# A change to a kernel

A Trainium2 kernel in raw Bass. Each change is traced through the code before it is run; then its result is given, and at the end why.

## The inputs

From the reference program:

~~~python
D_MODEL = 1024
BATCH = 1
SEQ = 1024
DEPTH = 1
N_MIXERS = 2
N_HGRN_LAYERS = (DEPTH + N_MIXERS - 1) // N_MIXERS
N_ATTN_LAYERS = (DEPTH - 1 + N_MIXERS - 1) // N_MIXERS
HGRN_HEAD_DIM = 128
HGRN_HEADS = D_MODEL // HGRN_HEAD_DIM
HGRN_CHUNK = 64
ATTN_HEADS = 16
ATTN_HEAD_DIM = D_MODEL // ATTN_HEADS
DILATED_GROUPS = ((128, 1), (512, 4), (2048, 16))
N_GROUPS = len(DILATED_GROUPS)
ATTN_BLOCK = 128
MLP_HIDDEN = 4 * D_MODEL
NORM_EPS = 1e-6
MIX_WIDTH = D_MODEL
CONV_WIDTH = MIX_WIDTH // 2
CONV_GROUPS = 8
CONV_K = 3
RET_WIDTH = MIX_WIDTH - CONV_WIDTH
RET_HEADS = 4
RET_HEAD_DIM = RET_WIDTH // RET_HEADS
RET_CHUNK = 128
ROPE_BASE = 10000.0
D_FF = 4 * D_MODEL
IN_COLS = 3 * CONV_WIDTH + 4 * RET_WIDTH
_drawn_inputs = setup_inputs
def setup_inputs(seed=0):
    out = dict(first_inputs(seed))
    for name, value in second_inputs(seed + 1).items():
        if name != "x":
            out[name + "_2"] = value
    return out
def setup_inputs(seed=0):
    import zlib
    import numpy as np
    out = dict(_drawn_inputs(seed))
    spreads = {}
    factors = {'hgrn_out_norm': 3.254, 'ret_norm_g_2': 3.215, 'norm_mlp': 2.721, 'conv_norm_g_2': 2.883}
    for name, (base, spread) in spreads.items():
        noise = np.random.default_rng([zlib.crc32(name.encode()), seed]).standard_normal(out[name].shape)
        drawn = base * np.exp(spread * noise) if base else spread * noise
        out[name] = __import__('jax').numpy.asarray(drawn.astype(out[name].dtype))
    for name, factor in factors.items():
        out[name] = (out[name] * factor).astype(out[name].dtype)
    return out
~~~

## The kernel

This version passes the check below. Parts that the changes do not touch are left out, as marked.

~~~python
from contextlib import ExitStack
import numpy as np
import concourse.bass as bass
from concourse import mybir
ALU = mybir.AluOpType
ACT = mybir.ActivationFunctionType
F32 = mybir.dt.float32
F32R = mybir.dt.float32r
U8 = mybir.dt.uint8
P = 128
D = 1024
S = 1024
KT = D // P
HALF = 512
NH = S // HALF
BLK = 128
NB = S // BLK
# ... lines 18 to 50 left out
HG_ORDER = ("v", "L7", "L0", "k", "L1", "kv", "L2", "T", "L3", "o", "L4", "L5", "L6", "back")
HG_NEWER = ("L0", "L1", "L2", "L3", "L4", "L5", "L6")
HG_OLDER = tuple(x for x in HG_ORDER if x not in HG_NEWER)
RET_ORDER = ("v", "kv", "o", "scores", "back", "k")
# ... lines 55 to 70 left out
        first = T_HGRN if n == 1 else T_HGRN2 + len(HG_ORDER) * (n - 2)
# ... lines 72 to 74 left out
    at = RET_ORDER.index(name)
# ... lines 76 to 87 left out
    n, stride, first = step
# ... lines 89 to 94 left out
    n, stride, first = step
# ... lines 96 to 98 left out
def build(nc, stream, x_t, gains, conv_w, lower_bound, head_rows, head_scalars, rope, ident_in, ones_in, masks_in, x_park, op_park, out_t):
    with ExitStack() as ctx:
        cursor = [(nc.sbuf_base + 63) // 64 * 64]
        def place(name, shape, dtype=F32, at=None):
            size = int(np.prod(shape[1:])) * (1 if dtype == U8 else 4)
            if at is None:
                at = cursor[0]
                cursor[0] += (size + 31) // 32 * 32
            return nc.alloc_sbuf_tensor_at(name, shape, dtype, offset=at)
# ... lines 108 to 113 left out
        KB = 1024
        at_x, at_r0, at_r1 = room(32 * KB), room(88 * KB), room(64 * KB)
        x_res = place("x_res", [P, KT, S], at=at_x)
        x_in = place("x_in", [P, KT, S], at=at_x)
        hi = [place(f"operand{r}_hi", [P, KT, S], F32R, at=a) for r, a in enumerate((at_r0, at_r1))]
        lo = [place(f"operand{r}_lo", [P, KT, S], F32R, at=a + 32 * KB) for r, a in enumerate((at_r0, at_r1))]
# ... lines 120 to 126 left out
        sq_sum = place("sq_sum", [P, NH, HALF], at=at_sum)
        g_in = place("g_in", [P, NH, HALF], at=at_sum)
        conv_u = place("conv_u", [P, S + 2], at=at_sum)
        at_work = at_r0 + 64 * KB
        work = place("work", [P, 4, HALF], at=at_work)
# ... lines 132 to 135 left out
        sig = place("sig", [P, NH, HALF], at=at_sig)
        sq_sum_g = place("sq_sum_g", [P, NH, HALF], at=at_inv)
# ... lines 138 to 162 left out
        op_hi = [place(f"wino{n}_hi", [P, 2, HALF], F32R, at=at_r1 + n * 8 * KB) for n in range(7)]
        op_lo = [place(f"wino{n}_lo", [P, 2, HALF], F32R, at=at_r1 + n * 8 * KB + 4 * KB) for n in range(7)]
        op_raw = [place(f"wino{n}", [P, 2, HALF], at=at_r1 + n * 8 * KB + 4 * KB) for n in range(7)]
        stage = place("stage", [P, 4, HALF], at=at_r1 + 56 * KB)
# ... lines 167 to 173 left out
        at_xop = [at_r0 + n * KB for n in (0, 8, 32, 40, 64, 72, 80)]
        xop_hi = [place(f"xop{n}_hi", [P, 2, HALF], F32R, at=at_xop[n]) for n in range(7)]
        xop_lo = [place(f"xop{n}_lo", [P, 2, HALF], F32R, at=at_xop[n] + 4 * KB) for n in range(7)]
        xop_raw = [place(f"xop{n}", [P, 2, HALF], at=at_xop[n] + 4 * KB) for n in range(7)]
        y_hi, y_lo = [None] * 7, [None] * 7
        for op, m, half in ((B11, 4, 0), (T1, 4, 1), (B21, 6, 0), (B22, 6, 1)):
            y_hi[op] = hi[0][:, m:m + 2, half * HALF:(half + 1) * HALF]
            y_lo[op] = lo[0][:, m:m + 2, half * HALF:(half + 1) * HALF]
        swapped = [place(f"swapped{n}", [P, 2, 2, HALF], F32R, at=at_x + n * 8 * KB) for n in range(len(SWAPPED))]
        for n, op in enumerate(SWAPPED):
            y_hi[op], y_lo[op] = swapped[n][:, 0], swapped[n][:, 1]
        y_raw = [None] * 8
        for n, op in enumerate((B11, B12, B21, T1)):
            y_raw[op] = place(f"y_raw{n}", [P, 2, HALF], at=at_r1 + (32 + 4 * n) * KB)
        for n, op in enumerate(SWAPPED):
            y_raw[op] = place(f"swapped_raw{n}", [P, 2, HALF], at=at_x + n * 8 * KB + 4 * KB)
        x_sq = place("x_sq", [P, NH, HALF], at=at_xop[T4])
# ... lines 191 to 196 stand in the diff
        r_k_t = place("ret_k_t", [P, NB, P], at=a + 4 * KB)
        r_v = place("ret_v", [P, NB, P], at=a + 8 * KB)
        r_state = place("ret_state", [P, NB, P], at=a + 12 * KB)
        a = at_r1 + 32 * KB
        r_q = place("ret_q", [P, S], at=a)
        r_k = place("ret_k", [P, S], at=a + 4 * KB)
        r_cos = place("ret_cos", [P, S], at=a + 8 * KB)
        r_sin = place("ret_sin", [P, S], at=a + 12 * KB)
        r_qx = place("ret_q_xi", [P, S], at=a + 16 * KB)
        r_v_t = place("ret_v_t", [P, S], at=a + 20 * KB)
# ... lines 207 to 209 left out
        prod_ps = ctx.enter_context(nc.psum_tensor("prod_ps", [P, 4, HALF], F32))
# ... lines 211 to 221 left out
        prod = sem("prod")
# ... lines 223 to 259 left out
        sq_ready = sem("sq_ready")
        norm_sum = sem("norm_sum")
# ... lines 262 to 284 left out
        banks = [prod_ps[:, n] for n in range(4)] + [side_ps[:, 0, 0:HALF], side_ps[:, 0, HALF:S]]
# ... lines 286 to 291 left out
        def plain_h(m):
            return [plain_raw[:, m + n % 2, (n // 2) * HALF:(n // 2 + 1) * HALF] for n in range(4)]
        Y_ORDER = SWAPPED + (T1,)
        PLAIN_ORDER = [piece for m in range(0, KT, 2) for piece in ((m, 0), (m + 1, 1), (m, 1), (m + 1, 0))]
        H_ORDER = (B11, T1, T2, B21, B22, T3, T4)
        def square_home(m, half):
            if m < X_WINO:
                return x_sq[:, half]
            if m < KT - 1:
                return x_raw[:, m + 1, half * HALF:(half + 1) * HALF]
            return stage[:, 0] if half else last_sq[:]
        early_product = side_ps[:, 0, HALF:S]
# ... lines 304 to 311 left out
        def _(sp):
# ... lines 313 to 323 left out
            def load_x(half, k):
                tok = slice(half * HALF, (half + 1) * HALF)
# ... lines 326 to 342 left out
            def two(n):
                return x_res[:, 2 * n:2 * n + 2]
# ... lines 345 to 348 left out
            def mlp(u_before, u0, index):
# ... lines 350 to 353 left out
                def fetch_behind(g, r, u, n):
                    if n < 2:
                        sp.wait_ge(up_prod, at(g, 14, 7 * (first_up + r) + (3, 5)[n]))
                    else:
                        sp.wait_ge(prod, at(g, 16, 2 * (u0 + u) + 4))
# ... lines 359 to 403 left out
            for k in range(KT):
# ... lines 405 to 407 left out
                sp.dma_start(x_res[:, k], x_t[k]).then_inc(x_again[k], 16)
# ... lines 409 to 411 left out
            for half in range(NH):
                for k in range(KT):
                    tok = slice(half * HALF, (half + 1) * HALF)
                    sp.wait_ge(final_tile, half * KT + k + 1)
                    sp.dma_start(out_t[k, :, tok], x_res[:, k, tok]).then_inc(stored, 16)
            sp.wait_ge(stored, 16 * NH * KT)
        @block.gpsimd
        def _(pool):
            def split_unit(u, slot, slot_free=None):
# ... lines 421 to 423 left out
                elif not (isinstance(u, int) and u < 2):
                    pool.wait_ge(prod, u * 2 - 2)
                pool.sem_inc(high_begun, 1)
# ... lines 427 to 433 left out
            def split_after_late_start(u, slot, seen):
# ... lines 435 to 441 left out
                pool.wait_ge(prod, u * 2 - 2)
# ... lines 443 to 450 left out
            def split_pair(u, slot, q):
# ... lines 452 to 464 left out
                pool.sem_inc(high_made, 1)
            def split_upper(u, r):
                pool.wait_ge(w_landed[1], u * 8 + 8)
                pool.wait_ge(prod, u * 2 - 2)
                pool.sem_inc(high_begun, 1)
# ... lines 470 to 481 left out
            def split_both(u, q):
# ... lines 483 to 499 left out
                for slot in range(2):
                    low(a22_lo[slot][:], w_raw[:, slot, 6:8], more_hi[slot][:, 4:6], 7 + slot).then_inc(w_split, 1)
                    pool.sem_inc(high_made, 1)
            def split_mlp(u0, index):
# ... lines 504 to 524 left out
                def add_gained(m):
                    pool.wait_ge(sq_ready, 32 + 4 * m + 4)
# ... lines 527 to 536 left out
                pool.sem_inc(w_split, PAIRS)
                pool.sem_inc(high_made, PAIRS)
                for slot in range(2):
                    pool.sem_inc(w_landed[slot], 16 * PAIRS // 2)
# ... lines 541 to 571 left out
        def _(pe):
# ... lines 573 to 577 left out
            def tiles(slot, half, region, ks, count=None, into=None):
                into = prod_ps[:, 2 * slot + half] if into is None else into
                act = slice(half * HALF, (half + 1) * HALF)
                for k in ks:
                    if count is not None:
                        pe.wait_ge(*count(k, half))
                    w_h, w_l = w_hi[:, slot, k], w_lo[:, slot, k]
                    a_h, a_l = hi[region][:, k, act], lo[region][:, k, act]
                    nc.tensor.matmul(into, w_h, a_h, start=(k == 0), stop=False)
                    nc.tensor.matmul(into, w_h, a_l, start=False, stop=False)
                    last = nc.tensor.matmul(into, w_l, a_h, start=False, stop=(k == KT - 1))
                return last
            def product(u, slot, half, region, count=None, mid=None):
                begin(u, slot, half)
                tiles(slot, half, region, range(KT // 2), count)
                if mid is not None:
                    mid()
                tiles(slot, half, region, range(KT // 2, KT), count).then_inc(prod, 1)
            def by_tile_then_half(ready, before):
                return lambda k, half: (ready, before + (2 * k + half + 1))
            def late_start(u, region, count, after):
                for b in range(4):
                    begin(u + b // 2, b // 2, b % 2)
                    last = tiles(b // 2, b % 2, region, range(KT - 1), count)
# ... lines 602 to 605 left out
                for b in range(4):
                    tiles(b // 2, b % 2, region, [KT - 1], count).then_inc(prod, 1)
            def units(u0, pairs, region, first=0):
                with pe.Fori(first, pairs) as j:
                    for slot in range(2):
                        for half in range(NH):
                            product(j * 2 + (u0 + slot), slot, half, region)
# ... lines 613 to 652 left out
            flat_sum = sq_sum[:].rearrange("p h t -> p (h t)")
            flat_sum_g = sq_sum_g[:].rearrange("p h t -> p (h t)")
            def norm_sums(t, count, total=flat_sum, chunks=range(NB)):
                all_taken(t)
                pe.wait_ge(norm_sum, count)
                sums(t % 2, total, chunks=chunks)
# ... lines 659 to 662 left out
            def stage_start(u, region, count, t_norm, sums_count, roots):
                product(u, 0, 0, region, count)
                norm_sums(t_norm, sums_count)
                product(u, 0, 1, region, count)
                norm_spread(t_norm + 1, roots)
                product(u + 1, 1, 0, region)
                product(u + 1, 1, 1, region)
            def hgrn_iteration(n, par, mid_start=False):
# ... lines 671 to 703 left out
                def chunk_kv():
                    if older:
                        taken_from(hgrn_step(n, "v"))
                        taken_from(hgrn_step(n, "k"))
                        blocks_128(pair_free(hgrn_step(n, "kv")), lambda c: h_k_t[:, c], lambda c: h_v[:, c], NB - 1)
# ... lines 709 to 734 left out
                for j, (uu, slot, half) in enumerate(slots):
                    if mid_start and j < 5:
                        continue
                    product(uu, slot, half, 0, mid=mids[j])
# ... lines 739 to 743 left out
            for _ in range(WARM_PRODUCTS):
                nc.tensor.matmul(prod_ps[:, 3], sig[:, 0, 0:P], sig[:, 0], start=True, stop=True)
            def tiles_as_split(u, count):
                for k in range(KT):
                    if k % 2 == 0 and k < 6:
                        pe.wait_ge(first_split[u], k // 2 + 1)
                    elif k == 6:
                        pe.wait_ge(w_split, u + 1)
                    last = tiles(u, 0, 0, [k], count)
                return last
            tiles_as_split(0, x_count).then_inc(prod, 1)
            tiles_as_split(1, None)
            tiles(0, 1, 0, range(KT), x_count).then_inc(prod, 1)
            tiles(1, 1, 0, range(KT)).then_inc(prod, 2)
            pe.wait_ge(w_split, 3)
            tiles(0, 0, 0, range(KT // 2), into=early_product)
            pe.wait_ge(tables_in, 16 * 3)
            norm_sums(T_NORM0, 1)
            tiles(0, 0, 0, range(KT // 2, KT - 1), into=early_product)
            norm_spread(T_NORM0 + 1, 1)
            tiles(0, 0, 0, [KT - 1], into=early_product).then_inc(prod, 1)
# ... lines 765 to 782 left out
            def wino(into, slot, which, operand, first):
                for kk in range(2):
                    w_h, w_l = weight(slot, which, kk)
                    a_h, a_l = operand[0][:, kk], operand[1][:, kk]
                    nc.tensor.matmul(into, w_h, a_h, start=first and kk == 0, stop=False, skip_group_check=not first)
                    nc.tensor.matmul(into, w_h, a_l, start=False, stop=False, skip_group_check=not first)
                    mm = nc.tensor.matmul(into, w_l, a_h, start=False, stop=kk == 1, skip_group_check=not first)
# ... lines 790 to 793 left out
            def end_sums(half):
                t = T_NORM4 + 2 * half
                (pair_free if half else all_taken)(t)
                pe.wait_ge(norm_sum, 6 + half)
# ... lines 798 to 804 left out
            def last_down(u, h_count, order):
                def piece(n, ks, count=None):
                    m, half = order[n]
                    act = slice(half * HALF, (half + 1) * HALF)
                    into = prod_ps[:, 2 * (m % 2) + half]
                    for k in ks:
                        if count is not None:
                            pe.wait_ge(*count(k, half))
                        at_w = 4 * (m % 2) + k
                        w_h, w_l = w_hi[:, m // 2 % 2, at_w], w_lo[:, m // 2 % 2, at_w]
                        a_h, a_l = hi[1][:, k, act], lo[1][:, k, act]
                        nc.tensor.matmul(into, w_h, a_h, start=k == 0, stop=False)
                        nc.tensor.matmul(into, w_h, a_l, start=False, stop=False)
                        mm = nc.tensor.matmul(into, w_l, a_h, start=False, stop=k == WINO - 1)
                    return mm
                def bank_of(n):
                    m, half = order[n]
                    return m % 2, half
                def whole(n):
                    m, half = order[n]
                    pe.wait_ge(w_split, u + m // 2 + 1)
                    ahead = [p for p in range(n) if bank_of(p) == bank_of(n)][-1]
                    pe.wait_ge(evac, 2 * u + ahead + 1)
                    piece(n, range(WINO)).then_inc(prod, 1)
                pe.wait_ge(w_split, u + 1)
                pe.wait_ge(evac, 2 * u - 4)
                for n in (0, 2, 3):
# ... lines 832 to 841 stand in the diff
                    for n in range(13, 16):
                        whole(n)
                    return
                end_sums(0)
                whole(13)
                end_spread(0)
                whole(14)
                whole(15)
                end_sums(1)
                end_spread(1)
            def mlp(u0, index, before, h_before, t_norm, count, roots):
# ... lines 853 to 872 left out
                def pairs(g):
                    for p in range(PAIRS):
# ... lines 875 to 905 left out
                        wino(bank_a[p % 2], slot, S3, h_op[T3], False).then_inc(prod, 2)
                def upper(into, i, half, first, start, mid=None):
                    act = slice(half * HALF, (half + 1) * HALF)
                    for kk in range(KT - X_WINO):
# ... lines 910 to 912 left out
                        if kk == 2 and mid is not None:
                            mid()
# ... lines 915 to 917 left out
                        nc.tensor.matmul(into, w_h, a_h, start=not more, stop=False, skip_group_check=not first)
                        nc.tensor.matmul(into, w_h, a_l, start=False, stop=False, skip_group_check=not first)
                        mm = nc.tensor.matmul(into, w_l, a_h, start=False, stop=kk == KT - X_WINO - 1,
# ... lines 921 to 924 left out
                def first_up_pair(u, into, after_p3, after_p7):
                    b_u, b_v, b_w, b_z = into
# ... lines 927 to 950 left out
                    wino(b_u, 0, A22, x_op[T4], False).then_inc(prod, 2)
                    upper(b_v, 0, 1, False, True).then_inc(up_prod, 1)
                    upper(b_u, 1, 0, False, True).then_inc(prod, 2)
                def up_pair(g, r, q, u, into, both_split=True, new=False, behind_down=False, fetched=False, in_last=None):
                    b_u, b_v, b_w = into[:3]
                    u += u0
                    def half(bank, slot, which, op, first, part, y_wait=None):
# ... lines 958 to 962 left out
                        if slot and y_wait is not None:
                            if new:
                                pe.wait_ge(y_ready, 4 * index + (2, 1, 3, 4)[y_wait])
                            elif fetched and y_wait:
                                pe.wait_ge(op_back[y_wait - 1], at(g, 16, 16 * (first_group + 1)))
                        return wino(bank, slot, which, (x_op, y_op)[slot][op], first and slot == 0)
                    def both(*product, y_wait=None):
                        half(bank, 0, *product)
                        return half(bank, 1, *product, y_wait=y_wait)
# ... lines 972 to 997 left out
                    half(b_u, 0, A22, T4, False, None).then_inc(prod, 2)
# ... lines 999 to 1001 left out
                    half(b_u, 1, A22, T4, False, None, 3).then_inc(prod, 2)
# ... lines 1003 to 1006 left out
                first_up_pair(u0, near_banks, lambda: norm_sums(t_norm, count), lambda: norm_spread(t_norm + 1, roots))
# ... lines 1008 to 1012 left out
                def h_count(k, half):
                    return h_ready, h_before + PLAIN_ORDER.index((k, half)) + 1
                last_down(u, h_count, LAST_ORDER if index else TILE_ORDER)
            mlp(U_MLP1, 0, 32, 0, T_NORM1, 2, HEADS1 + 2)
            def ret_old(n, name):
                pair = all_taken(ret_step(n, name))
                if name == "v":
                    pe.wait_ge(v_t_ready, n + 1)
                    turn(pair, r_v_t)
                elif name == "kv":
                    blocks_128(pair, lambda c: r_k_t[:, c], lambda c: r_v[:, c], NB - 1)
                elif name == "o":
                    pe.wait_ge(states_ready, n + (HEADS1 + 1))
                    outputs(pair, r_v, r_s, r_state, r_qx)
                else:
                    pe.wait_ge(o_normed, n + (HEADS1 + 1))
                    turn(pair, o_keep)
# ... lines 1030 to 1038 left out
            def both_sums(half):
                pe.wait_ge(norm_sum, 3 + half)
                if half:
                    pe.wait_ge(gained_added, KT)
                for n, total in enumerate((flat_sum, flat_sum_g)):
                    if half == 0:
                        pair_free(T_NORM2 + n)
                    sums((T_NORM2 + n) % 2, total, chunks=half_chunks(half), finished=half == 1)
            def both_norms():
                pe.wait_ge(rms_paired, 1)
                norm_spread(T_NORM2 + 2, HEADS1 + 3, 1)
                spread((T_NORM2 + 3) % 2)
            def ret_iteration(n, par, first=False):
                u = n * 3 + U_IN2
                s0, s1 = par, 1 - par
                def old(name):
# ... lines 1055 to 1066 stand in the diff
                product(u + 2, s0, 0, 0)
                if not first:
                    ret_new(n, "scores")
                product(u + 2, s0, 1, 0, mid=None if first else lambda: ret_old(n - 1, "back"))
                if first:
                    ret_new(n, "scores")
                ret_new(n, "k")
            ret_iteration(0, 0, True)
            ret_iteration(1, 1)
            with pe.Fori(1, HEADS2 // 2) as i:
# ... lines 1077 to 1079 left out
            product(U_G2, 0, 0, 0, mid=lambda: ret_old(last_head, "v"))
            ret_old(last_head, "kv")
            product(U_G2, 0, 1, 0)
            ret_old(last_head, "o")
            product(U_G2 + 1, 1, 0, 0)
            product(U_G2 + 1, 1, 1, 0)
            product(U_G2 + 2, 0, 0, 0)
            ret_old(last_head, "back")
            product(U_G2 + 2, 0, 1, 0)
            for half in range(NH):
                product(U_G2 + 3, 1, half, 0)
# ... lines 1091 to 1100 left out
            for j in range(CONV_TILES):
                for part in range(3):
                    u = U_CONV + 3 * j + part
                    product(u, u % 2, 0, 0)
                    if j and part == 1:
                        conv_spread(j - 1)
                    product(u, u % 2, 1, 0, mid=(lambda: conv_sums(j - 1)) if j and part == 0 else None)
# ... lines 1108 to 1113 left out
        def _(dve):
            def tokens(half):
                return slice(half * HALF, (half + 1) * HALF)
            def bank(slot, half):
                return prod_ps[:, 2 * slot + half]
            def wait_prod(u, half):
                dve.wait_ge(prod, u * 2 + (half + 1))
# ... lines 1121 to 1125 left out
            def factor(t, chunks=slice(0, NB)):
                nc.vector.tensor_scalar(one_norm[:, chunks], done_step(t)[:, chunks], 1.0 / D, EPS,
                                        ALU.mult, ALU.add).then_inc(taken(t), 1)
# ... lines 1129 to 1134 left out
            def scaled(dst, u, slot, half, product=None):
                wait_prod(u, half)
                nc.vector.tensor_tensor(dst, bank(slot, half) if product is None else product, inv_rms[:, tokens(half)], ALU.mult
                                        ).then_inc(evac, 1)
            nc.vector.memset(sig[:, 0], 0.0).then_inc(warm, 1)
            nc.vector.memset(sq_sum[:], 0.0)
            dve.wait_ge(gains_in, 16)
            def add_squares(half, slot, total, count):
                dve.wait_ge(sq_ready, count)
                return nc.vector.tensor_tensor(total[:, half], total[:, half], work[:, slot], ALU.add)
            def low_part(src, m, half, region, gain_row, count):
                dve.wait_ge(u_high, count)
                nc.vector.scalar_tensor_tensor(
                    lo[region][:, m, tokens(half)], src[:, m, tokens(half)], gain[:, gain_row, m:m + 1],
                    hi[region][:, m, tokens(half)].bitcast(F32), ALU.mult, ALU.subtract
                ).then_inc(u_ready, 1)
            def add_first(n):
# ... lines 1152 to 1155 left out
                add_squares(n // KT, n % 4, sq_sum, n + 1).then_inc(sq_added, 1)
            for k in range(KT):
                low_part(x_in, k, 0, 0, G_MIX1, k + 1)
            dve.wait_ge(params_in, 16 * 3)
            nc.vector.tensor_tensor(lb[:, 1], lb[:, 0], lb[:, 0], ALU.subtract).then_inc(lb_step, 1)
            for k in range(KT):
                low_part(x_in, k, 1, 0, G_MIX1, KT + k + 1)
# ... lines 1163 to 1172 left out
            nc.vector.tensor_scalar(lb[:, 4], lb[:, 3], -1.0, 1.0, ALU.mult, ALU.add)
# ... lines 1174 to 1176 left out
            dve.sem_inc(norm_sum, 1)
            factor(T_NORM0)
            nc.vector.tensor_copy(inv_rms[:, 0:HALF], done_step(T_NORM0 + 1)[:, 0:HALF])
            dve.drain()
            dve.wait_ge(half_spread, 1)
            dve.sem_inc(taken(T_NORM0 + 1), 1)
# ... lines 1183 to 1189 left out
            def gate_mul(o, gain_row, h, half, count):
                dve.wait_ge(g_sig, count)
                if o is ho:
                    dve.wait_ge(heads_back, h + 1)
                nc.vector.scalar_tensor_tensor(g_in[:, half], g_in[:, half], gain[:, gain_row, h:h + 1],
                                               sig[:, half], ALU.mult, ALU.mult)
# ... lines 1196 to 1198 left out
            def gate_low(h, half, count):
                dve.wait_ge(u_high, count)
# ... lines 1201 to 1203 left out
            def norm_factor(count):
                dve.wait_ge(o_squared, count)
                nc.vector.tensor_reduce(one_norm, o_sq[:].rearrange("p (c v) -> p c v", c=NB),
                                        mybir.AxisListType.X, ALU.add)
                dve.drain()
                nc.vector.tensor_scalar(one_norm, one_norm, 1.0 / P, EPS, ALU.mult, ALU.add)
# ... lines 1210 to 1216 left out
            def hgrn_iteration(n, par):
# ... lines 1218 to 1267 left out
                def second(j):
# ... lines 1269 to 1271 left out
                    elif j >= 4:
                        dve.wait_ge(q_sig, n * 2 + (j - 3))
                        q = h_q[par][:, tokens(j - 4)]
                        last = nc.vector.scalar_tensor_tensor(q, q, float(P) ** -0.5, sig[:, j - 4],
# ... lines 1276 to 1293 left out
                if older:
                    step = hgrn_step(n, "kv")
                    kv = done_step(step).rearrange("p (c v) -> p c v", c=NB)
                    nc.vector.tensor_copy(h_state[:, 1], kv[:, 0])
                    for c in range(1, NB - 1):
                        dve.drain()
                        last = nc.vector.scalar_tensor_tensor(
                            h_state[:, c + 1], h_state[:, c], h_d[LEVELS - 1][:, c:c + 1], kv[:, c],
                            ALU.mult, ALU.add)
                    last.then_inc(taken(step), 1)
                    dve.drain()
                    dve.sem_inc(states_ready, 1)
# ... lines 1306 to 1330 left out
                if project:
                    dve.wait_ge(gates, n * 2 + 2)
                    at = slice(n, n + 1) if static else bass.ds(n, 1)
                    nc.vector.tensor_scalar(h_d[0][:], h_d[0][:], lb[:, 4, at], lb[:, 3, at], ALU.mult, ALU.add)
# ... lines 1335 to 1351 left out
            hgrn_iteration(HEADS1 + 1, 1)
            def gate(u0, o, gain_row, h, half, g_before, high_before):
                gate_take(u0, h, half)
                gate_mul(o, gain_row, h, half, g_before + 2 * h + half + 1)
                gate_low(h, half, high_before + 2 * h + half + 1)
            for h in range(6, HEADS1):
                for half in range(NH):
                    gate(U_G1, ho, G_OUT1, h, half, 0, 16)
            def advance(u0, make_operand, gain_row, high_before, sq_before, with_gain=False):
                dve.drain()
# ... lines 1362 to 1379 stand in the diff
                        if half == 0 and m % 2 == 0 and m < 2 * len(SWAPPED):
                            dve.wait_ge(x_back[m // 2], 16 * PARKS[0])
                        nc.vector.tensor_tensor(x_res[:, m, tokens(half)], bank(m % 2, half),
                                                x_res[:, m, tokens(half)], ALU.add).then_inc(evac, 1)
# ... lines 1384 to 1392 stand in the diff
            def weight_sums(landed, slot_free, slot):
                dve.wait_ge(w_landed[slot], landed)
                dve.wait_ge(*slot_free)
                raw, made = w_raw[:, slot], s12[slot]
                nc.vector.tensor_tensor(made[:, 0:2], raw[:, 4:6], raw[:, 6:8], ALU.add)
                dve.drain()
                nc.vector.tensor_tensor(made[:, 2:4], made[:, 0:2], raw[:, 0:2], ALU.subtract
                                        ).then_inc(w_sum, 1)
            def more_weight_sums(slot, slot_free=None):
                raw, made = w_raw[:, slot], s34[slot]
# ... lines 1403 to 1408 left out
            def advance_to_mlp(u0, index, gain_row, high_before, sq_before, t_norm, reload=False):
                dve.drain()
                nc.vector.memset(sq_sum[:], 0.0)
                def finish(m, half):
                    n = 2 * m + half + 1
                    if m >= X_WINO:
                        low_part(x_res, m, half, 0, gain_row, high_before + n)
                    dve.wait_ge(sq_ready, sq_before + n)
                    nc.vector.tensor_tensor(sq_sum[:, half], sq_sum[:, half], square_home(m, half), ALU.add)
# ... lines 1418 to 1438 left out
                def first_weights():
                    u = u0 + KT
                    weight_sums(u * 8 + 16, (prod, 2 * u - 2), 0)
# ... lines 1442 to 1444 left out
                for m in range(KT):
                    for half in range(NH):
# ... lines 1447 to 1449 left out
                        nc.vector.tensor_tensor(x_res[:, m, tokens(half)], bank(m % 2, half),
                                                x_res[:, m, tokens(half)], ALU.add).then_inc(evac, 1)
                        if m or half:
                            finish(*divmod(2 * m + half - 1, 2))
                        if (m, half) in extra:
                            extra[m, half]()
                finish(KT - 1, 1)
                dve.drain()
                dve.sem_inc(norm_sum, 1)
# ... lines 1459 to 1461 left out
                for n, (op, other) in enumerate(((T2, T1), (T3, B12))):
                    dve.wait_ge(x_parked[n], 16 * (index * PARKS[0] + 1))
                    for kk in range(2):
                        part = nc.vector.scalar_tensor_tensor(
                            y_raw[op][:, kk], x_res[:, 6 + kk, tokens(1)], gain[:, gain_row, 6 + kk:7 + kk],
# ... lines 1467 to 1475 left out
            def mlp(u0, index, h_before, t_norm, finish):
# ... lines 1477 to 1490 left out
                def take(g, p, name, m, half, src):
# ... lines 1492 to 1494 left out
                    nc.vector.tensor_tensor(x_res[:, m, tokens(half)], src, x_res[:, m, tokens(half)],
                                            ALU.add).then_inc(down_taken, 1)
                def nothing():
                    pass
                def finish_up(g, r, u, b, h, before22=nothing, before12=nothing, before21=nothing, before11=nothing,
# ... lines 1500 to 1505 left out
                    def end_c12():
                        nc.vector.tensor_tensor(c12, b_v, c21, ALU.add)
# ... lines 1508 to 1514 left out
                    nc.vector.tensor_tensor(c12, b_w, c12, ALU.add)
# ... lines 1516 to 1520 left out
                    nc.vector.tensor_tensor(c22, b_u, c22, ALU.add).then_inc(up_taken, 1)
                    before22()
                    dve.drain()
                    if start:
                        wait_up(6)
                        nc.vector.tensor_tensor(c22, b_z, c22, ALU.add)
# ... lines 1527 to 1533 left out
                def sums(g, u, slot, free=None):
                    if free is None:
                        free = prod, at(g, 16, 2 * (u0 + u) - 2)
# ... lines 1537 to 1549 left out
                def near_phase(g):
# ... lines 1551 to 1554 left out
                    combine(T2, op_raw[T3][:], stage_b11, ALU.add)
# ... lines 1556 to 1567 left out
                def take_pairs(g):
                    for p in range(PAIRS):
# ... lines 1570 to 1587 left out
                        dve.wait_ge(prod, at(g, 16, 2 * (u0 + 6 + p) + 2))
                        nc.vector.tensor_tensor(x_res[:, m + 1, tokens(1)], a, x_res[:, m + 1, tokens(1)],
                                                ALU.add).then_inc(evac, 2)
                        if p < PAIRS - 1:
                            sums(g, 8 + p, p % 2)
                        else:
                            more_weight_sums(1, (prod, at(g, 16, 2 * (u0 + 11) - 2)))
# ... lines 1595 to 1624 left out
                def plain_lows(m, h):
                    for n, (k, half) in enumerate(PLAIN_ORDER[2 * m:2 * m + 4]):
# ... lines 1627 to 1632 left out
                dve.sem_inc(taken(t_norm + 1), 1)
                plain_lows(2, plain_h(2))
                finish(u0 + PLAIN_DOWN[index])
            mlp(U_MLP1, 0, 0, T_NORM1, lambda u: advance(u, True, G_END1_MIX2, 48, 32, with_gain=True))
            t = T_NORM2
            nc.vector.tensor_scalar(tok_rms[:, 0, :, 0], done_step(t)[:, 0:NB], 1.0 / D, EPS,
                                    ALU.mult, ALU.add).then_inc(taken(t), 1)
# ... lines 1640 to 1645 left out
            nc.vector.tensor_scalar(tok_rms[:, 1, :, 0], tok_rms[:, 1, :, 0], EPS, None, ALU.add)
# ... lines 1647 to 1658 left out
            def end_of_block1(*tiles):
                for m in tiles:
                    nc.vector.scalar_tensor_tensor(x_res[:, m], x_res[:, m], gain[:, G_END1, m:m + 1],
# ... lines 1662 to 1677 left out
            def ret_states(n):
                step = ret_step(n, "kv")
                kv = done_step(step).rearrange("p (c v) -> p c v", c=NB)
# ... lines 1681 to 1688 left out
                dve.sem_inc(states_ready, 1)
            def ret_out(n):
# ... lines 1691 to 1693 left out
                dve.sem_inc(o_kept, 1)
# ... lines 1695 to 1702 left out
            def ret_iteration(n, par, first=False):
                u, s0, s1 = n * 3 + U_IN2, par, 1 - par
# ... lines 1705 to 1720 left out
                dve.sem_inc(qk_ready, 1)
# ... lines 1722 to 1736 left out
                dve.sem_inc(v_t_ready, 1)
# ... lines 1738 to 1769 left out
            def conv_factor(j):
                t = T_CONV + 2 * j
                nc.vector.tensor_scalar(tok_rms[:, 0].rearrange("p c g -> p (c g)"),
                                        done_step(t)[:, 0:2 * NB], 1.0 / CONV_GROUP, EPS,
                                        ALU.mult, ALU.add).then_inc(taken(t), 1)
# ... lines 1775 to 1781 left out
            def conv_y(j):
# ... lines 1783 to 1786 left out
                dve.sem_inc(y_full, 2)
# ... lines 1788 to 1793 left out
            for j in range(CONV_TILES):
                u = U_CONV + 3 * j
                scaled(conv_u[:, 2:2 + HALF], u, u % 2, 0)
                if j:
                    conv_factor(j - 1)
                scaled(conv_u[:, 2 + HALF:], u, u % 2, 1)
# ... lines 1800 to 1802 left out
                for half in range(NH):
                    scaled(sig[:, half], u + 1, (u + 1) % 2, half)
                    dve.drain()
                    part = conv_u[:, 2 + half * HALF:2 + (half + 1) * HALF]
                    nc.vector.tensor_tensor(part, part, sig[:, half], ALU.mult)
# ... lines 1808 to 1811 left out
                for tap in (1, 2):
                    dve.drain()
                    nc.vector.scalar_tensor_tensor(o_keep[:], conv_u[:, tap:tap + S], cw[:, tap, j:j + 1],
                                                   o_keep[:], ALU.mult, ALU.add)
                for half in range(NH):
                    scaled(sig[:, half], u + 2, u % 2, half)
                    dve.drain()
                    nc.vector.tensor_tensor(o_keep[:, tokens(half)], o_keep[:, tokens(half)], sig[:, half],
                                            ALU.mult)
                dve.drain()
                dve.sem_inc(o_kept, 1)
# ... lines 1823 to 1826 left out
            def last_advance(u0):
                dve.drain()
                nc.vector.memset(sq_sum[:], 0.0)
                tokens_of = [slice(h * NB // 2, (h + 1) * NB // 2) for h in range(NH)]
                def take(n):
# ... lines 1832 to 1834 left out
                    dve.wait_ge(prod, 2 * u0 + n + 1)
                    nc.vector.tensor_tensor(x_res[:, m, tokens(half)], bank(m % 2, half),
                                            x_res[:, m, tokens(half)], ALU.add).then_inc(evac, 1)
                def add(n):
                    if n and LAST_ORDER[n - 1][1] == LAST_ORDER[n][1]:
                        dve.drain()
                    add_squares(LAST_ORDER[n][1], 2 * ((n + 1) % 2), sq_sum, 81 + n)
                def half_summed():
                    dve.drain()
                    dve.sem_inc(norm_sum, 1)
                def finals(half, tiles):
                    t = T_NORM4 + 2 * half + 1
                    rms = done_step(t)[:, tokens(half)]
                    for m in tiles:
                        nc.vector.scalar_tensor_tensor(
                            x_res[:, m, tokens(half)], x_res[:, m, tokens(half)], gain[:, G_FINAL, m:m + 1],
                            rms, ALU.mult, ALU.mult).then_inc(final_tile, 1)
                first_half = 2 * KT - 4
                for n in range(first_half):
                    take(n)
                    if n:
                        add(n - 1)
                add(first_half - 1)
# ... lines 1858 to 1860 left out
                add(first_half)
                take(first_half + 1)
                add(first_half + 1)
# ... lines 1864 to 1866 left out
                add(first_half + 2)
                take(first_half + 3)
                finals(0, range(3, 4))
                add(first_half + 3)
# ... lines 1871 to 1877 left out
        def _(act):
# ... lines 1879 to 1882 left out
            def tokens(half):
                return slice(half * HALF, (half + 1) * HALF)
            act.wait_ge(warm, 1)
            nc.scalar.activation(sig[:, 1, 0:8], sig[:, 0, 0:8], ACT.Square)
            act.wait_ge(gains_in, 16)
            def high_part(src, m, half, gain_row):
                nc.scalar.activation(hi[0][:, m, tokens(half)], src[:, m, tokens(half)], ACT.Copy,
                                     scale=gain[:, gain_row, m:m + 1]).then_inc(u_high, 1)
            def first_square(n):
                if n >= 4:
                    act.wait_ge(sq_added, n - 3)
                nc.scalar.activation(work[:, n % 4], x_in[:, n % KT, tokens(n // KT)], ACT.Square).then_inc(sq_ready, 1)
# ... lines 1895 to 1905 left out
            def root(count, view):
                act.wait_ge(var_ready, count)
# ... lines 1908 to 1910 left out
            nc.scalar.activation(inv_rms[:, HALF:S], side_ps[:, 1, HALF:S], ACT.Copy).then_inc(half_spread, 1)
            def sigmoid_g(u0, h, half):
                act.wait_ge(evac, 2 * (u0 + h) + half + 1)
                nc.scalar.activation(sig[:, half], g_in[:, half], ACT.Sigmoid).then_inc(g_sig, 1)
# ... lines 1915 to 1917 left out
            def squares_o(count):
                act.wait_ge(o_kept, count - HEADS1)
                nc.scalar.activation(o_sq[:], o_keep[:], ACT.Square).then_inc(o_squared, 1)
# ... lines 1921 to 1941 left out
            def take_o(n):
                step = hgrn_step(n, "o")
                o = done_step(step)
                nc.scalar.activation(o_sq[:], o, ACT.Square).then_inc(o_squared, 1)
                nc.scalar.activation(o_keep[:], o, ACT.Copy).then_inc(taken(step), 1)
            def take_back(n):
# ... lines 1948 to 1951 left out
                act.sem_inc(heads_back, 1)
            def hgrn_iteration(n, par):
# ... lines 1954 to 1959 left out
                def q_sigmoid(half):
                    act.wait_ge(evac, g + (half + 5))
                    nc.scalar.activation(sig[:, half], h_q[par][:, tokens(half)], ACT.Sigmoid
# ... lines 1963 to 2036 left out
            gate_high(10)
            gate_sigmoid(11)
            take_back(HEADS1 + 1)
            gate_high(11)
            for j in range(12, 2 * HEADS1):
                gate_sigmoid(j)
                gate_high(j)
            def advance(u0, make_operand, gain_row, with_gain=False):
                for m in range(KT):
                    for half in range(NH):
# ... lines 2047 to 2059 stand in the diff
                nc.scalar.activation(w_hi[:, slot, 0:4], w_raw[:, slot, 0:4], ACT.Copy).then_inc(w_high, 1)
            def high_s12(slot, sums_made):
                act.wait_ge(w_sum, sums_made)
                nc.scalar.activation(w_hi[:, slot, 4:8], s12[slot][:], ACT.Copy).then_inc(w_high, 1)
            def high_s34(slot, sums_made):
                act.wait_ge(w_sum, sums_made)
                nc.scalar.activation(more_hi[slot][:, 0:4], s34[slot][:], ACT.Copy).then_inc(w_high, 1)
            def high_a22(slot):
                nc.scalar.activation(more_hi[slot][:, 4:6], w_raw[:, slot, 6:8], ACT.Copy).then_inc(w_high, 1)
            def weight_highs(landed, slot_free, slot, sums_before, fourth=None):
                act.wait_ge(w_landed[slot], landed)
                act.wait_ge(prod, slot_free)
# ... lines 2072 to 2077 left out
            def advance_to_mlp(u0, index, gain_row):
# ... lines 2079 to 2083 left out
                def scale(m, half):
                    op = (B21, B22)[half] if m >= 2 else (B11, T3)[half]
                    nc.scalar.activation(xop_raw[op][:, m % 2], x_res[:, m, tokens(half)], ACT.Copy,
                                         scale=gain[:, gain_row, m:m + 1]).then_inc(x_scaled, 1)
                for m in range(KT):
                    for half in range(NH):
# ... lines 2090 to 2092 left out
                        else:
                            high_part(x_res, m, half, gain_row)
                        nc.scalar.activation(square_home(m, half), x_res[:, m, tokens(half)], ACT.Square
                                             ).then_inc(sq_ready, 1)
# ... lines 2097 to 2099 left out
                        elif (m, half) == (2, 0):
                            high_of(T1, 1)
                        elif (m, half) == (3, 1):
# ... lines 2103 to 2108 left out
                            act.sem_inc(u_high, 2 * X_WINO)
                        elif (m, half) == (6, 1):
# ... lines 2111 to 2113 left out
            def mlp(u0, index, count, finish):
# ... lines 2115 to 2124 left out
                def relu_copy(g, r, u, h, b):
                    act.wait_ge(prod, at(g, 16, 2 * (u0 + u) + 4))
# ... lines 2127 to 2130 left out
                def squares_early(g, r, h, then=None):
                    for n, at_h in enumerate((0, 3)):
                        act.wait_ge(h_made, at(g, 4, 2 * (first_up + r) + n + 1))
                        nc.scalar.activation(h[at_h], h[at_h], ACT.Square).then_inc(h_sq, 1)
                        if then is not None:
                            then(n)
                def squares_late(g, r, u, h, b, then=None, between=None, behind=None):
                    act.wait_ge(evac, at(g, 16, 2 * (u0 + u) + 2))
                    nc.scalar.activation(h[2], h[2], ACT.Square).then_inc(h_sq, 1)
# ... lines 2140 to 2147 left out
                    nc.scalar.activation(h[1], h[1], ACT.Square).then_inc(h_sq, 1)
# ... lines 2149 to 2152 left out
                def unit_free(g, u):
                    act.wait_ge(prod, at(g, 16, 2 * (u0 + u) - 2))
# ... lines 2155 to 2225 left out
                def scale_new():
                    row = (G_MLP1, G_MLP2)[index]
                    for op, m, half in ((B11, 4, 0), (B12, 4, 1), (B21, 6, 0)):
                        for kk in range(2):
                            part = nc.scalar.activation(y_raw[op][:, kk], x_res[:, m + kk, tokens(half)], ACT.Copy,
# ... lines 2231 to 2253 left out
                root(count, one_norm)
# ... lines 2255 to 2289 left out
                finish(u0 + PLAIN_DOWN[index])
            mlp(U_MLP1, 0, HEADS1 + 2, lambda u: advance(u, True, G_END1_MIX2, True))
            act.wait_ge(prod, 2 * U_IN2)
# ... lines 2293 to 2321 left out
            def last_squares(u0):
                for n, (m, half) in enumerate(LAST_ORDER):
                    act.wait_ge(evac, 2 * u0 + n + 1)
                    nc.scalar.activation(work[:, 2 * ((n + 1) % 2)], x_res[:, m, tokens(half)], ACT.Square
                                         ).then_inc(sq_ready, 1)
# ... lines 2327 to 2330 left out
    first = ("P1", "P5", "P6", "P2", "P3")
# ... lines 2332 to 2357 left out
    half = P // 2
# ... lines 2359 to 2435 left out
~~~

## The check

Each version is built for the chip and then run in the instruction-level simulator with its race detector on. The run must end, and the outputs must be finite and agree with the reference within bounds. A version can fail by a data race, a semaphore race, a deadlock, NaN or inf, wrong values, a read of memory that it has not written, or a refusal by the build. The simulator fills memory that was never written with NaN and refuses most reads of bytes that still belong to an earlier tile.

## Change 1, to the kernel above

~~~diff
--- before.py
+++ after.py
@@ -191,6 +191,11 @@
         x_raw = place("x_raw", [P, KT, S], at=at_r0 + 32 * KB)
         last_sq = place("last_sq", [P, HALF], at=at_sig + 2 * KB)
         plain_raw = place("plain_raw", [P, KT, S], at=at_r1 + 32 * KB)
+        LATE_PIECES = tuple((n, gained) for n in range(10, 2 * KT) for gained in range(2 - n % 2))
+        late_sq = place("late_sq", [P, 8, HALF], at=at_r0 + 72 * KB)
+        def late_home(n, gained):
+            i = LATE_PIECES.index((n, gained))
+            return late_sq[:, i] if i < 8 else work[:, i - 8]
         ro = place("ret_o", [P, HEADS2, S], at=at_r1)
         a = at_r1 + 16 * KB
         r_s = place("ret_scores", [P, NB, BLK], at=a)
@@ -832,10 +837,12 @@
                     piece(n, (0, 1), h_count)
                 pe.wait_ge(evac, 2 * u - 2)
                 piece(1, (0, 1), h_count)
-                for n in range(4):
+                for n in range(2):
                     piece(n, (2,), h_count)
-                for n in range(4):
+                for n in range(2):
                     piece(n, (3,), h_count).then_inc(prod, 1)
+                for n in range(2, 4):
+                    piece(n, (2, 3), h_count).then_inc(prod, 1)
                 for n in range(4, 13):
                     whole(n)
                 if order is not LAST_ORDER:
@@ -1055,12 +1062,13 @@
                     return None if first else lambda: ret_old(n - 1, name)
                 count = by_tile_then_half(u_ready, 48) if first else None
                 product(u, s0, 0, 0, count, mid=old("v"))
+                if not first:
+                    ret_old(n - 1, "kv")
+                product(u, s0, 1, 0, count)
                 if first:
                     both_sums(0)
+                    both_sums(1)
                 else:
-                    ret_old(n - 1, "kv")
-                product(u, s0, 1, 0, count, mid=(lambda: both_sums(1)) if first else None)
-                if not first:
                     ret_old(n - 1, "o")
                 product(u + 1, s1, 0, 0, mid=both_norms if first else None)
                 product(u + 1, s1, 1, 0)
@@ -1362,18 +1370,21 @@
                 nc.vector.memset(sq_sum[:], 0.0)
                 if with_gain:
                     nc.vector.memset(sq_sum_g[:], 0.0)
-                def finish(m, half, low_last=False):
+                def add_late(piece, gained):
+                    half = piece % 2
+                    dve.wait_ge(sq_ready, sq_before + 2 * piece + gained + 1)
+                    total = sq_sum_g if gained else sq_sum
+                    nc.vector.tensor_tensor(total[:, half], total[:, half], late_home(piece, gained), ALU.add)
+                def finish(m, half):
                     n = 2 * m + half + 1
-                    if make_operand and not low_last:
+                    if make_operand:
                         low_part(x_res, m, half, 0, gain_row, high_before + n)
-                    if with_gain:
+                    if not with_gain:
+                        add_squares(half, 2 * (n % 2), sq_sum, sq_before + n)
+                    elif (n - 1, 0) not in LATE_PIECES:
                         add_squares(half, 2 * (n % 2), sq_sum, sq_before + 2 * n - 1)
                         if half == 0:
                             add_squares(half, 2 * (n % 2) + 1, sq_sum_g, sq_before + 2 * n)
-                    else:
-                        add_squares(half, 2 * (n % 2), sq_sum, sq_before + n)
-                    if make_operand and low_last:
-                        low_part(x_res, m, half, 0, gain_row, high_before + n)
                 for m in range(KT):
                     for half in range(NH):
                         wait_prod(u0 + m, half)
@@ -1384,9 +1395,16 @@
                         if m or half:
                             finish(*divmod(2 * m + half - 1, 2))
                 if with_gain:
+                    for piece, gained in LATE_PIECES:
+                        if piece % 2 == 0:
+                            add_late(piece, gained)
                     dve.drain()
                     dve.sem_inc(norm_sum, 1)
-                finish(KT - 1, 1, with_gain)
+                finish(KT - 1, 1)
+                if with_gain:
+                    for piece, gained in LATE_PIECES:
+                        if piece % 2:
+                            add_late(piece, gained)
                 dve.drain()
                 dve.sem_inc(norm_sum, 1)
             X_ORDER = (B11, T1, B21, B22, T2, T3, T4)
@@ -2047,13 +2065,14 @@
                         act.wait_ge(evac, 2 * (u0 + m) + half + 1)
                         if make_operand:
                             high_part(x_res, m, half, gain_row)
-                        slot = 2 * ((half + 1) % 2)
-                        nc.scalar.activation(work[:, slot], x_res[:, m, tokens(half)], ACT.Square
-                                             ).then_inc(sq_ready, 1)
+                        slot, n = 2 * ((half + 1) % 2), 2 * m + half
+                        late = with_gain and (n, 0) in LATE_PIECES
+                        nc.scalar.activation(late_home(n, 0) if late else work[:, slot], x_res[:, m, tokens(half)],
+                                             ACT.Square).then_inc(sq_ready, 1)
                         if with_gain:
                             if half and m >= 2:
                                 act.wait_ge(gained_added, m - 1)
-                            into = sig[:, m % 2] if half else work[:, slot + 1]
+                            into = sig[:, m % 2] if half else late_home(n, 1) if late else work[:, slot + 1]
                             nc.scalar.activation(into, x_res[:, m, tokens(half)], ACT.Square,
                                                  scale=gain[:, G_END1, m:m + 1]).then_inc(sq_ready, 1)
             def high_raw(slot):
~~~

### Trace

1. The diff, in order.
 - Placement: `LATE_PIECES`, `late_sq` [P, 8, HALF] at `at_r0 + 72 * KB`, and `late_home`.
 - `last_down`: k-tiles 2 and 3 for pieces 0 to 3 are reordered; touches `prod_ps` and `prod`.
 - `ret_iteration` on PE: `both_sums(0)` and `both_sums(1)` now both follow the second product; `norm_sum`, `gained_added`.
 - DVE `advance`: squares of pieces 10 to 15 are added later by `add_late`; `sq_sum`, `sq_sum_g`, `sq_ready`. The low/add swap of the last piece goes.
 - DVE tail: even late adds stand before the first `norm_sum` increment, odd ones before the second.
 - ACT `advance`: late squares go to `late_home`.

2. Size and indices. For n = 10..15, `range(2 - n % 2)` gives two entries for even n and one for odd n. The list is (10,0), (10,1), (11,0), (12,0), (12,1), (13,0), (14,0), (14,1), (15,0), nine entries. Indices 0 to 7 use `late_sq`, and (15,0) has index 8, hence `work[:, 0]`. `late_sq` takes 8 * 512 * 4 = 16 KiB, from 72 to 88 KiB, exactly the end of `room(88 * KB)`. `work` covers 64 to 72 KiB, so the two do not overlap. ACT writes fp32 to SBUF and DVE reads fp32 from SBUF, which is legal.

3. Could `late_sq` overwrite live data? `at_xop` places operands at 72 and 80 KiB, and `x_sq` is in an xop slot. Those are read by the up products and the earlier norm, before the last down pieces on PE. ACT writes piece 10 only after the evac of that down piece, which followed `prod`, and matmuls complete in program order. `last_down` reads `hi[1]` and `lo[1]`, in r1. Any other names in 72 to 88 KiB are in left-out lines, so nothing more is claimed there.

4. Does piece 15 overwrite `work[:, 0]` too early? Its last user is piece 9 (half 1, slot 0), read by DVE with n = 10, slot 2 * (10 % 2) = 0. DVE runs that in `finish(4, 1)`, after the take of piece 10 and before the take of piece 11. ACT writes piece 15 after the evac increment of the take of piece 15. DVE is a strict FIFO, so the read is finished by then. Closed.

5. Semaphore counts. With `sq_before` = 32, ACT increments twice per piece: plain makes 32 + 2p + 1, gained makes 32 + 2p + 2. `add_late` waits 32 + 2p + gained + 1: for (10,0) 53, for (10,1) 54, for (14,1) 62, for (15,0) 63. All match. Pool's `32 + 4 * m + 4` for odd half of m = 7 is 64, matching the gained square of piece 15, still in `sig`. `finish` skips exactly pieces 10 to 15, so each square is added once.

6. `last_down`. Old order: k=2 for 0..3, then k=3 for 0..3. New: k=2 for 0, 1; k=3 for 0, 1; then (2, 3) for piece 2 and piece 3. Each piece still starts at k == 0 in its own bank and stops at k = 3 = WINO - 1. `prod` still rises by 1 for pieces 0, 1, 2, 3 in that order. The `h_ready` producer does not depend on these products, so no cycle appears.

7. `both_sums`. Half 0 waits `norm_sum` 3 and runs the two `pair_free` calls; half 1 waits 4 and `gained_added` 8. DVE reaches the second increment after waits on ACT only, and ACT waits on evac and Pool. The product before it waits on `u_ready`, supplied by `low_part`. No cycle. `both_norms` still comes later, inside the u+1 product.

8. Ordering among the new adds. The printed tail issues on DVE:
 - `add_late(10, 0)`: `sq_sum[:, 0] = sq_sum[:, 0] + late`
 - `add_late(10, 1)`: the same on `sq_sum_g[:, 0]`
 - (12,0), (12,1), (14,0), (14,1)
 - then `dve.drain()`, the increment, and `finish(7, 1)`, which is only a `low_part`
 - (11,0), (13,0), (15,0), all on `sq_sum[:, 1]`, then `dve.drain()`.
 Does anything order (11,0)'s write with (13,0)'s read of the same 512 columns? The only thing between them is `dve.wait_ge(sq_ready, 59)`. That count is reached by ACT squaring piece 13, which waited for the evac of the take of piece 13. That take was issued before the post-loop adds. So the wait says nothing about the completion of add (11,0).

9. Could queue order close it? The Trainium skill, in the VectorE page on the DRAIN, says the pipeline flush does not make a same-engine read-after-write safe, and that a tail just written is read stale with no semaphore between. It names a semaphore or one intervening DVE op as removing it. For the odd chain there is no intervening op: (11,0), (13,0) and (15,0) are adjacent, and a wait is handled by the sequencer alone.

10. How did the earlier adds stand? Before, the take of piece 2 was issued after `finish(0)`. Piece 2's `low_part` waited `u_high`, which ACT raised only after that take's evac. So the add of piece 0 was known complete before the add of piece 2 on the same half. Moving the adds past all takes removes that chain. In `last_advance`, `add` calls `dve.drain()` exactly where neighbouring adds share a half, even where a take lies between; `add_late` has no such drain.

11. Even chain: between (10,0) and (12,0) on `sq_sum[:, 0]` there is one DVE op, the add to `sq_sum_g`. No semaphore or drain orders the pair: the wait for 57 comes from the evac of piece 12, earlier than either add. The chip may survive this by the intervening op, but for an ordering check it is the same unordered pair, and it comes first.

12. Weighing. Space, counts, slots, PE order and deadlock all close. What remains is a read-modify-write chain on `sq_sum` with no drain or completion wait, present on every schedule: (10,0) to (12,0) first, then the adjacent (11,0), (13,0), (15,0). The forecast is that the race detector reports unordered accesses to `sq_sum`. The doubt is whether the detector treats DVE instructions as ordered by their queue; the drains all over the passing code speak against that.

Verdict before the run: it fails with a data race (chance of passing: 14 in 100).

### Result

The version failed with a data race.

~~~text
RaceCondition: Single-core race (core 0)
READ(sq_sum_59) without proper synchronization with prior op WRITE(sq_sum_59) which is DVE instruction #1267, but this READ is only synchronized with DVE instructions through #1263.
Prior Instruction I-11377 : DVE TensorTensor wait:S[sq_ready]>=53 out=[dt.float32@sq_sum_59_set:[[1024, 128], [1, 512]]] in=[dt.float32@sq_sum_59_set:[[1024, 128], [1, 512]], dt.float32@late_sq_162_set:[[4096, 128], [1, 512]]] op=AluOpType.add 
Current Instruction I-11381 : DVE TensorTensor wait:S[sq_ready]>=57 out=[dt.float32@sq_sum_59_set:[[1024, 128], [1, 512]]] in=[dt.float32@sq_sum_59_set:[[1024, 128], [1, 512]], dt.float32@late_sq_162_set+1536:[[4096, 128], [1, 512]]] op=AluOpType.add 
~~~

## Trying a fix

Steps 8 and 11 found this. DVE instruction #1267, I-11377, waits for 53 and is add (10,0); I-11381 waits for 57 and is (12,0), reading `late_sq` at 3 * 512 = 1536. Both rewrite `sq_sum[:, 0]`. The repair drains before each late add, covering `sq_sum_g` and the odd chain.

~~~diff
--- before.py
+++ after.py
@@ -1373,4 +1373,5 @@
                 def add_late(piece, gained):
                     half = piece % 2
+                    dve.drain()
                     dve.wait_ge(sq_ready, sq_before + 2 * piece + gained + 1)
                     total = sq_sum_g if gained else sq_sum
~~~

Each late add now starts after all earlier DVE work, so the pairs (10,0) to (12,0) to (14,0), the gained ones and (11,0), (13,0), (15,0) are ordered. No count or space total changes, and a drain waits for no other engine, so no cycle is added. The remaining risk is a fault the first one hid, such as another user of the 72 to 88 KiB bytes in left-out lines; that weighs moderately. Chance of passing: 85 in 100.

The patched version passed the check.

The run confirms that draining before each late add clears the report and that no second fault stood behind it in the simulator; the patched version was not run on a chip. The drain is a cure and keeps every part of the change. It adds more order than needed: the drains before (10,0), (10,1), (11,0), (12,1) and (14,1) part no dependent adds that were still unordered.

## Why change 1 failed

The message gives the deciding rule: queue order on DVE does not count as synchronization. Before the change, each add's wait on `sq_ready` came from a take issued after the earlier add on the same half, so the earlier add was covered; the `u_high` wait of `low_part` did the same for every piece but the last, whose add came before its `low_part`. On a chip, the VectorE page reports that one intervening DVE op removed the measured staleness; the reported pair has one, the odd adds none. Its cases are a scalar operand and a tail read, so harm to these 512-column adds is not shown.

The trace in hindsight. The forecast was right. Step 8 decided it, by showing that the `sq_ready` count stems from a take issued before the late adds; step 11 picked the very pair reported, and step 10 gave the protection that was lost. The result settles the doubt of step 12. Step 3 left open any names in 72 to 88 KiB on left-out lines; the patched version met no fault there. It drains the odd chain that steps 8 and 9 named as well.

To carry over. When accumulations on the Vector engine are moved or regrouped, check for every two adds to the same bytes that at least one wait between them is for an event ordered after the completion of the earlier add, or that a drain stands between them.
